# A change to a kernel

A Trainium2 kernel in Tile. Each change is traced through the code before it is run; then its result is given, and at the end why.

## The inputs

From the reference program:

~~~python
D_MODEL = 1024
BATCH = 1
SEQ = 1024
DEPTH = 2
N_EVEN = (DEPTH + 1) // 2
N_ODD = DEPTH // 2
ALPHA = (2 * DEPTH) ** 0.25
BETA = (8 * DEPTH) ** -0.25
LN_EPS = 1e-5
SC_WIDTH = D_MODEL
SC_KERNEL = 3
SSM_INNER = D_MODEL
SSM_HEADDIM = 64
SSM_HEADS = SSM_INNER // SSM_HEADDIM
SSM_GROUPS = 2
SSM_STATE = 128
SSM_CONV = 4
SSM_CHUNK = 128
SSM_XBC = SSM_INNER + 2 * SSM_GROUPS * SSM_STATE
MIX0_IN = 3 * SC_WIDTH + SSM_INNER + SSM_XBC + SSM_HEADS
MIX0_OUT = SC_WIDTH + SSM_INNER
FOX_HEADS = 16
FOX_HEADDIM = D_MODEL // FOX_HEADS
FOX_WIDTH = FOX_HEADS * FOX_HEADDIM
FOX_IN = 3 * FOX_WIDTH + FOX_HEADS
FOX_BLOCK = 128
D_FF = 2816
FFN_KERNEL = 3
kernel_name = 'hybrid_sconv_ssd_fox_deepnorm'
~~~

The reference program's inputs, by name, type and shape:

~~~text
x: float32 [1, 1024, 1024]
sc_ssm_w_in: float32 [1, 1024, 5648]
sc_conv_w: float32 [1, 3, 1024]
ssm_conv_w: float32 [1, 4, 1536]
ssm_conv_b: float32 [1, 1536]
ssm_dt_bias: float32 [1, 16]
ssm_a_log: float32 [1, 16]
ssm_d: float32 [1, 16]
ssm_norm_g: float32 [1, 1024]
sc_ssm_w_out: float32 [1, 2048, 1024]
fox_w_in: float32 [1, 1024, 3088]
fox_b_f: float32 [1, 16]
fox_w_out: float32 [1, 1024, 1024]
ffn_w_up: float32 [2, 1024, 5632]
ffn_conv_w: float32 [2, 3, 5632]
ffn_conv_b: float32 [2, 5632]
ffn_w_down: float32 [2, 2816, 1024]
ln_mix_g: float32 [2, 1024]
ln_mix_b: float32 [2, 1024]
ln_ffn_g: float32 [2, 1024]
ln_ffn_b: float32 [2, 1024]
~~~

## The kernel

This version passes the check below.

~~~python
import math
from contextlib import ExitStack
import concourse.bass as bass
import concourse.tile as tile
from concourse import mybir
from concourse._compat import with_exitstack
from concourse.masks import make_identity
F32 = mybir.dt.float32
F32R = mybir.dt.float32r
AF = mybir.ActivationFunctionType
ALU = mybir.AluOpType
PSUM = bass.MemoryType.PSUM
DRAM = bass.MemoryType.DRAM
P = 128
L = 1024
D = 1024
NT = L // P
KD = D // P
NH = 16
DFF = 2816
NFF = DFF // P
ALPHA = 4.0 ** 0.25
EPS = 1e-5
GF = 2
GO = 2
MASKED = 1e38
LAG = 1
FILL = 44
class Net:
    def __init__(self, ctx, tc, io):
        self.ctx, self.tc, self.nc, self.io = ctx, tc, tc.nc, io
        pool = lambda name, **k: ctx.enter_context(tc.tile_pool(name=name, **k))
        self.const = pool("const", bufs=1)
        self.xp = pool("xT", bufs=1)
        self.wp = pool("w", bufs=1)
        self.ps = pool("ps", bufs=1, space=PSUM)
        self.mm_next = 0
        self.low_engine = self.nc.vector
        self.dr = pool("dr", bufs=1, space=DRAM)
        self.small = pool("small", bufs=4)
        self.consts()
    def mm_ps(self, among=(0, 1, 2)):
        n = among[self.mm_next % len(among)]
        self.mm_next += len(among) > 1
        return self.ps.tile([P, L], F32, tag=f"mm{n}", name="mm")
    def sm_ps(self):
        return self.ps.tile([P, 512], F32, tag="sm", name="sm", bufs=2)
    def consts(self):
        nc, c, io = self.nc, self.const, self.io
        self.ident = c.tile([P, P], F32, name="ident")
        make_identity(nc, self.ident)
        self.tri = c.tile([P, P], F32, name="tri")
        nc.gpsimd.memset(self.tri, 1.0)
        nc.gpsimd.affine_select(out=self.tri, in_=self.tri, compare_op=ALU.is_ge, fill=0.0,
                                base=0, pattern=[[1, P]], channel_multiplier=-1)
        self.ones = c.tile([P, P], F32, name="ones")
        nc.gpsimd.memset(self.ones, 1.0)
        self.nhalf = c.tile([P, 16], F32, name="nhalf")
        nc.gpsimd.memset(self.nhalf, -0.5)
    def params(self):
        nc, c, io = self.nc, self.const, self.io
        def load(name, shape, src):
            t = c.tile(shape, F32, name=name)
            nc.sync.dma_start(t, src)
            return t
        self.ffn_cw = load("ffn_cw", [P, 2, 44, 3], io["ffn_conv_w"])
        self.ffn_cb = load("ffn_cb", [P, 2, 44], io["ffn_conv_b"])
        self.sc_cw = load("sc_cw", [P, 8, 3], io["sc_conv_w"])
        self.ssm_cw = load("ssm_cw", [P, 12, 4], io["ssm_conv_w"])
        self.ssm_cb = load("ssm_cb", [P, 12], io["ssm_conv_b"])
        self.norm_g = load("norm_g", [P, 8], io["ssm_norm_g"])
        row = lambda a: a.broadcast_to([P, a.shape[-1]])
        self.dt_bias = load("dt_bias", [P, NH], row(io["ssm_dt_bias"]))
        self.a_log = load("a_log", [P, NH], row(io["ssm_a_log"]))
        self.d_skip = load("d_skip", [P, NH], row(io["ssm_d"]))
        self.b_f = load("b_f", [P, NH], row(io["fox_b_f"]))
    def split(self, high, low, src, engine=None):
        self.nc.scalar.copy(high, src)
        (engine or self.nc.vector).tensor_sub(low, src, high.bitcast(F32))
    def weight(self, src, pool=None, bufs=2):
        raw = self.wp.tile([P, D], F32, tag="wraw", name="wraw", bufs=2)
        self.nc.sync.dma_start(raw, src)
        pool = pool or self.wp
        h = pool.tile([P, D], F32R, tag="wh", name="wh", bufs=bufs)
        l = pool.tile([P, D], F32R, tag="wl", name="wl", bufs=bufs)
        self.split(h, l, raw, self.low_engine)
        return h, l
    def new_xT(self):
        self.xh = self.xp.tile([P, KD, L], F32R, tag="xh", name="xh")
        self.xl = self.xp.tile([P, KD, L], F32R, tag="xl", name="xl")
        self.fresh = 3
    def project_steps(self, srcs, among=(0, 1, 2), each=48):
        nc = self.nc
        ws = [src if isinstance(src, tuple) else self.weight(src) for src in srcs]
        ps = [self.mm_ps(among) for _ in srcs]
        steps = [(k, t, n, half) for k in range(KD) for t in range(len(srcs)) for n in range(3) for half in range(2)]
        if len(srcs) == 1 and (self.fresh > 0 or len(among) == 1):
            self.fresh -= 1
            steps.sort(key=lambda s: s[3])
        for i, (k, t, n, half) in enumerate(steps):
            h, l = ws[t]
            w, x = ((h, self.xh), (h, self.xl), (l, self.xh))[n]
            hs = slice(half * 512, half * 512 + 512)
            nc.tensor.matmul(ps[t][:, hs], lhsT=w[:, k * P:(k + 1) * P], rhs=x[:, k, hs],
                             start=(k == 0 and n == 0), stop=(k == KD - 1 and n == 2))
            if i % each == each - 1:
                yield
        return ps
    def project(self, *srcs):
        steps = self.project_steps(srcs)
        while True:
            try:
                next(steps)
            except StopIteration as stop:
                return stop.value if len(srcs) > 1 else stop.value[0]
    def conv(self, out, ps, w, bias=None):
        nc = self.nc
        K = w.shape[-1]
        if bias is None:
            nc.scalar.activation(out, ps, AF.Copy, scale=w[:, K - 1:K])
        else:
            nc.scalar.activation(out, ps, AF.Identity, scale=w[:, K - 1:K], bias=bias)
        for s in range(1, K):
            nc.vector.scalar_tensor_tensor(out=out[:, s:], in0=ps[:, :L - s], scalar=w[:, K - 1 - s:K - s],
                                           in1=out[:, s:], op0=ALU.mult, op1=ALU.add)
    def down(self, ys, ws, evac):
        nc = self.nc
        for i in range(NT):
            ts = slice(i * P, (i + 1) * P)
            ps = self.mm_ps()
            for j, ((yh, yl), (wh, wl)) in enumerate(zip(ys, ws)):
                for n, (y, w) in enumerate(((yh, wh), (yh, wl), (yl, wh))):
                    for half in range(2):
                        hs = slice(half * 512, half * 512 + 512)
                        nc.tensor.matmul(ps[:, hs], lhsT=y[:, ts], rhs=w[:, hs],
                                         start=(j == 0 and n == 0), stop=(j == len(ys) - 1 and n == 2))
            evac(i, ps)
    def log1p_exp_neg_abs(self, x, tmp):
        nc, V = self.nc, self.nc.vector
        e, d, z, p = tmp
        nc.scalar.activation(e, x, AF.Abs)
        nc.scalar.activation(e, e, AF.Exp, scale=-1.0)
        V.tensor_scalar_add(d, e, 2.0)
        V.reciprocal(d, d)
        V.tensor_mul(d, d, e)
        V.tensor_mul(z, d, d)
        V.tensor_scalar_mul(p, z, 1.0 / 17)
        for c in (15, 13, 11, 9, 7, 5, 3):
            V.scalar_tensor_tensor(out=p, in0=p, scalar=1.0 / c, in1=z, op0=ALU.add, op1=ALU.mult)
        V.scalar_tensor_tensor(out=p, in0=p, scalar=1.0, in1=d, op0=ALU.add, op1=ALU.mult)
        return p
    def inv_sqrt(self, out, var, n):
        v = self.small.tile([P, n], F32, tag="isq", name="isq")
        self.nc.vector.tensor_scalar_add(v, var, EPS)
        self.nc.gpsimd.tensor_tensor(out, v, self.nhalf[:, :n], op=ALU.pow)
    def thin_weight(self, src):
        nc = self.nc
        raw = self.wp.tile([P, KD, P], F32, tag="wraw", name="wraw", bufs=2)
        nc.gpsimd.memset(raw, 0.0)
        nc.sync.dma_start(raw[:, :, :NH], src)
        h = self.wp.tile([P, D], F32R, tag="wh", name="wh", bufs=2)
        l = self.wp.tile([P, D], F32R, tag="wl", name="wl", bufs=2)
        self.split(h, l, raw.rearrange("p k c -> p (k c)"))
        return h, l
    def token_major_16(self, ps, t):
        nc = self.nc
        nc.scalar.copy(t[:NH], ps[:NH])
        tp = self.sm_ps()
        for i in range(NT):
            nc.tensor.transpose(tp[:, i * NH:(i + 1) * NH], t[:NH, i * P:(i + 1) * P], self.ident[:NH, :NH])
        return tp
    def ln_params(self, pool, g, b):
        lg = pool.tile([P, D], F32, name="lng")
        lb = pool.tile([P, D], F32, name="lnb")
        self.nc.sync.dma_start(lg, g.broadcast_to([P, D]))
        self.nc.sync.dma_start(lb, b.broadcast_to([P, D]))
        return lg, lb
    def layer_norm(self, r, rsum, lg, lb, junk):
        nc, V = self.nc, self.nc.vector
        t = lambda name: self.small.tile([P, 1], F32, tag=name, name=name)
        nm, sq, rs = t("nm"), t("sq"), t("rs")
        V.tensor_scalar_mul(nm, rsum, -1.0 / D)
        nc.scalar.activation(junk, r, AF.Square, bias=nm, accum_out=sq)
        V.scalar_tensor_tensor(out=r, in0=r, scalar=nm, in1=lg, op0=ALU.add, op1=ALU.mult)
        V.tensor_scalar(sq, sq, 1.0 / D, EPS, op0=ALU.mult, op1=ALU.add)
        nc.gpsimd.tensor_tensor(rs, sq, self.nhalf[:, :1], op=ALU.pow)
        V.scalar_tensor_tensor(out=r, in0=r, scalar=rs, in1=lb, op0=ALU.mult, op1=ALU.add)
    def to_xT(self, i, r):
        nc = self.nc
        ts = slice(i * P, (i + 1) * P)
        for q in range(2):
            ps = self.sm_ps()
            for k in range(4):
                nc.tensor.transpose(ps[:, k * P:(k + 1) * P], r[:, (4 * q + k) * P:(4 * q + k + 1) * P], self.ident)
            ks = slice(4 * q, 4 * q + 4)
            self.split(self.xh[:, ks, ts], self.xl[:, ks, ts], ps.rearrange("p (k t) -> p k t", k=4))
    def ffn(self, layer, r, last):
        nc, tc, io = self.nc, self.tc, self.io
        xh, xl = self.xh, self.xl
        with tc.tile_pool(name=f"ffn{layer}", bufs=1) as fp:
            lg, lb = self.ln_params(fp, io["ln_ffn_g"][layer], io["ln_ffn_b"][layer])
            junk = fp.tile([P, D], F32, tag="ug", name="junk", bufs=4)
            rsum = self.small.tile([P, NT], F32, tag="rsum", name="rsum", bufs=1)
            def up(j):
                t = []
                for c in (j, NFF + j):
                    ps = self.project(io["ffn_w_up"][layer, c])
                    a = fp.tile([P, L], F32, tag="ug", name="ug", bufs=4)
                    self.conv(a, ps, self.ffn_cw[:, layer, c], self.ffn_cb[:, layer, c:c + 1])
                    t.append(a)
                u, g = t
                nc.scalar.activation(g, g, AF.Silu)
                nc.vector.tensor_mul(u, u, g)
                h = fp.tile([P, L], F32R, tag="hh", name="hh", bufs=GF + 2)
                l = fp.tile([P, L], F32R, tag="hl", name="hl", bufs=GF + 2)
                self.split(h, l, u)
                return h, l
            ys = []
            for g in range(0, NFF, GF):
                first, final = g == 0, g + GF == NFF
                while len(ys) < (NFF if g + 2 * GF >= NFF else g + GF + 1):
                    ys.append(up(len(ys)))
                ws = [self.weight(io["ffn_w_down"][layer, j], fp, GF + 1) for j in range(g, g + GF)]
                if final and not last:
                    self.new_xT()
                def evac(i, ps):
                    nc.vector.scalar_tensor_tensor(out=r[i], in0=r[i], scalar=ALPHA if first else 1.0, in1=ps,
                                                   op0=ALU.mult, op1=ALU.add,
                                                   **({"accum_out": rsum[:, i:i + 1]} if final else {}))
                    if final:
                        self.layer_norm(r[i], rsum[:, i:i + 1], lg, lb, junk)
                        if last:
                            nc.sync.dma_start(io["out"][i * P:(i + 1) * P, :], r[i])
                        else:
                            self.to_xT(i, r[i])
                self.down(ys[g:g + GF], ws, evac)
    def mixer0(self):
        nc, tc, io = self.nc, self.tc, self.io
        V = nc.vector
        win = io["sc_ssm_w_in"]
        self.new_xT()
        self.fresh = 0
        first = []
        for k in range(KD):
            if k < 2:
                first.append(self.weight(win[32 + k]))
            raw = self.rp.tile([P, L], F32, tag=f"r{k}", name="xraw")
            nc.sync.dma_start(raw, io["xT"][k])
            self.split(self.xh[:, k, :], self.xl[:, k, :], raw)
        ya_d = self.dr.tile([8, P, L], F32, name="ya_d")
        acs_d = self.dr.tile([P, P], F32, name="acs_d")
        u_d = self.dr.tile([8, P, L], F32, name="u_d")
        with ExitStack() as s1:
            cq = s1.enter_context(tc.tile_pool(name="cq", bufs=1))
            xs = [self.rp.tile([P, D], F32, tag=f"r{c}", name=f"xs{c}") for c in range(NT)]
            with ExitStack() as s2:
                sp = s2.enter_context(tc.tile_pool(name="ssd", bufs=1))
                started = self.project(*first)
                self.params()
                sm = lambda name: sp.tile([P, P], F32, name=name)
                chead = lambda a: a.rearrange("p (c h) -> p c h", h=NH)
                over_c = lambda a: a.unsqueeze(1).broadcast_to([P, NT, NH])
                dps = self.token_major_16(self.project(self.thin_weight(io["sc_ssm_w_dt"])), cq.tile([P, L], F32, tag="cv", name="t16", bufs=2))
                dtr, dt, dta = sm("dtr"), sm("dt"), sm("dta")
                V.tensor_add(chead(dtr), chead(dps[:, :P]), over_c(self.dt_bias))
                lp = self.log1p_exp_neg_abs(dtr, [sm(n) for n in ("e", "d", "z", "p")])
                V.tensor_scalar_max(dtr, dtr, 0.0)
                V.scalar_tensor_tensor(out=dt, in0=lp, scalar=2.0, in1=dtr, op0=ALU.mult, op1=ALU.add)
                ea = self.small.tile([P, NH], F32, tag="ea", name="ea", bufs=1)
                nc.scalar.activation(ea, self.a_log, AF.Exp)
                V.scalar_tensor_tensor(out=chead(dta), in0=chead(dt), scalar=-1.0, in1=over_c(ea),
                                       op0=ALU.mult, op1=ALU.mult)
                aps = self.sm_ps()
                nc.tensor.matmul(aps[:, :P], lhsT=self.tri, rhs=dta, start=True, stop=True)
                acs, eacs, cd, dtd = sm("acs"), sm("eacs"), sm("cd"), sm("dtd")
                V.tensor_copy(acs, aps[:, :P])
                nc.scalar.activation(eacs, aps[:, :P], AF.Exp)
                tps = self.sm_ps()
                nc.tensor.matmul(tps[:, :P], lhsT=self.ones, rhs=dta, start=True, stop=True)
                nc.scalar.activation(cd, tps[:, :P], AF.Exp)
                V.tensor_sub(dtd, tps[:, :P], acs)
                nc.scalar.activation(dtd, dtd, AF.Exp)
                V.tensor_mul(dtd, dtd, dt)
                rps = self.sm_ps()
                nc.tensor.transpose(rps[:, :P], acs, self.ident)
                acsT = sm("acsT")
                V.tensor_copy(acsT, rps[:, :P])
                nc.sync.dma_start(acs_d, acsT)
                bch, cch, btok = [], [], []
                for j in range(12):
                    ps = started[j] if j < 2 else self.project(win[32 + j])
                    if j < 8:
                        a = cq.tile([P, L], F32, tag="cv", name="cv", bufs=2)
                    else:
                        a = sp.tile([P, L], F32, name=f"bc{j}")
                        (bch if j < 10 else cch).append(a)
                    self.conv(a, ps, self.ssm_cw[:, j], self.ssm_cb[:, j:j + 1])
                    nc.scalar.activation(a, a, AF.Silu)
                    if j >= 10:
                        continue
                    if j >= 8:
                        b = sp.tile([P, L], F32, name=f"btok{j - 8}")
                        btok.append(b)
                    for q in range(2):
                        tp = self.sm_ps()
                        for c in range(4):
                            nc.tensor.transpose(tp[:, c * P:(c + 1) * P], a[:, (4 * q + c) * P:(4 * q + c + 1) * P], self.ident)
                        if j >= 8:
                            nc.scalar.copy(b[:, q * 512:q * 512 + 512], tp)
                        else:
                            for c in range(4):
                                nc.scalar.copy(xs[4 * q + c][:, j * P:(j + 1) * P], tp[:, c * P:(c + 1) * P])
                state = [None, None]
                def ssd(c, g):
                    cs = slice(c * P, (c + 1) * P)
                    gs = slice(g * 512, g * 512 + 512)
                    hs = slice(c * NH + g * 8, c * NH + g * 8 + 8)
                    heads = lambda a: a.rearrange("p (h d) -> p h d", h=8)
                    per_head = lambda a, n: a[:, hs].unsqueeze(2).broadcast_to([P, 8, n])
                    xc = xs[c][:, gs]
                    R = sp.tile([P, L], F32, tag="R", name="R", bufs=3)
                    nc.sync.dma_start(R, acs_d[hs, :].rearrange("h t -> (h t)").unsqueeze(0).broadcast_to([P, L]))
                    for h in range(8):
                        V.tensor_scalar(R[:, h * P:(h + 1) * P], R[:, h * P:(h + 1) * P],
                                        acs[:, hs.start + h:hs.start + h + 1], 0.0, op0=ALU.subtract, op1=ALU.min)
                    nc.scalar.activation(R, R, AF.Exp)
                    cps = self.sm_ps()
                    nc.tensor.matmul(cps[:, :P], lhsT=bch[g][:, cs], rhs=cch[g][:, cs], start=True, stop=True)
                    cb = sp.tile([P, P], F32, tag="cb", name="cb", bufs=2)
                    V.tensor_mul(cb, cps[:, :P], self.tri)
                    V.tensor_mul(heads(R), heads(R), cb.unsqueeze(1).broadcast_to([P, 8, P]))
                    xdt = sp.tile([P, 512], F32, tag="xdt", name="xdt", bufs=2)
                    V.tensor_mul(heads(xdt), heads(xc), per_head(dt, 64))
                    yps = self.sm_ps()
                    for h in range(8):
                        nc.tensor.matmul(yps[:, h * 64:(h + 1) * 64], lhsT=R[:, h * P:(h + 1) * P],
                                         rhs=xdt[:, h * 64:(h + 1) * 64], start=True, stop=True)
                    if c < NT - 1:
                        xdd = sp.tile([P, 512], F32, tag="xdd", name="xdd", bufs=2)
                        V.tensor_mul(heads(xdd), heads(xc), per_head(dtd, 64))
                        sps = self.sm_ps()
                        nc.tensor.matmul(sps, lhsT=btok[g][:, cs], rhs=xdd, start=True, stop=True)
                    V.tensor_mul(heads(xc), heads(xc), self.d_skip[:, g * 8:g * 8 + 8].unsqueeze(2).broadcast_to([P, 8, 64]))
                    V.tensor_add(xc, xc, yps)
                    if c > 0:
                        ops = self.sm_ps()
                        nc.tensor.matmul(ops, lhsT=cch[g][:, cs], rhs=state[g], start=True, stop=True)
                        yo = sp.tile([P, 512], F32, tag="yo", name="yo", bufs=2)
                        V.tensor_mul(heads(yo), heads(ops), per_head(eacs, 64))
                        V.tensor_add(xc, xc, yo)
                    if c < NT - 1:
                        S = sp.tile([P, 512], F32, tag=f"S{g}", name=f"S{g}", bufs=2)
                        if c == 0:
                            V.tensor_copy(S, sps)
                        else:
                            V.tensor_mul(heads(S), heads(state[g]), per_head(cd, 64))
                            V.tensor_add(S, S, sps)
                        state[g] = S
                for j in range(8):
                    ps = self.project(win[8 + j])
                    cc = cq.tile([P, L], F32, tag="cv", name="cv", bufs=2)
                    nc.scalar.copy(cc, ps)
                    ps = self.project(win[16 + j])
                    V.tensor_mul(cc, cc, ps)
                    q = cq.tile([P, L], F32, tag="q", name="q", bufs=2)
                    self.conv(q, cc, self.sc_cw[:, j])
                    ps = self.project(win[j])
                    V.tensor_mul(q, q, ps)
                    nc.sync.dma_start(ya_d[j], q)
                    for g in range(2):
                        ssd(j, g)
            qps = self.sm_ps()
            for j in range(8):
                ps = self.project(win[24 + j])
                u = cq.tile([P, L], F32, tag="cv", name="u", bufs=2)
                nc.scalar.activation(u, ps, AF.Silu)
                for q in range(2):
                    tp = self.sm_ps()
                    hs = slice(q * 512, q * 512 + 512)
                    for c in range(4):
                        nc.tensor.transpose(tp[:, c * P:(c + 1) * P], xs[4 * q + c][:, j * P:(j + 1) * P], self.ident)
                    V.tensor_mul(u[:, hs], u[:, hs], tp)
                nc.sync.dma_start(u_d[j], u)
                sq = cq.tile([P, L], F32, tag="q", name="sq", bufs=2)
                nc.scalar.activation(sq, u, AF.Square)
                for i in range(NT):
                    nc.tensor.matmul(qps[:, j * 8 + i:j * 8 + i + 1], lhsT=sq[:, i * P:(i + 1) * P],
                                     rhs=self.ones[:, 0:1], start=True, stop=True)
            ms = self.small.tile([P, 16], F32, tag="ms", name="ms", bufs=1)
            V.tensor_reduce(out=ms.rearrange("p (g i) -> p g i", g=2),
                            in_=qps[:, :64].rearrange("p (g j i) -> p g i j", g=2, j=4),
                            axis=mybir.AxisListType.X, op=ALU.add)
            V.tensor_scalar_mul(ms, ms, 1.0 / 512)
            rstd = self.const.tile([P, 16], F32, name="rstd")
            self.inv_sqrt(rstd, ms, 16)
            r = [self.rp.tile([P, D], F32, tag=f"r{i}", name=f"r{i}") for i in range(NT)]
            for i in range(NT):
                nc.sync.dma_start(r[i], io["x"][i * P:(i + 1) * P, :])
            op = s1.enter_context(tc.tile_pool(name="op", bufs=1))
            lg, lb = self.ln_params(op, io["ln_mix_g"][0], io["ln_mix_b"][0])
            junk = cq.tile([P, D], F32, tag="q", name="junk", bufs=2)
            rsum = self.small.tile([P, NT], F32, tag="rsum", name="rsum", bufs=1)
            for g0 in range(0, 16, GO):
                ys, ws = [], []
                for j in range(g0, g0 + GO):
                    h = op.tile([P, L], F32R, tag="yh", name="yh", bufs=GO + 1)
                    l = op.tile([P, L], F32R, tag="yl", name="yl", bufs=GO + 1)
                    raw = op.tile([P, L], F32, tag="yr", name="yr", bufs=2)
                    nc.sync.dma_start(raw, ya_d[j] if j < 8 else u_d[j - 8])
                    if j < 8:
                        self.split(h, l, raw)
                    else:
                        gcol = self.norm_g[:, j - 8:j - 7]
                        nc.scalar.activation(h, raw, AF.Copy, scale=gcol)
                        V.scalar_tensor_tensor(out=l, in0=raw, scalar=gcol, in1=h.bitcast(F32),
                                               op0=ALU.mult, op1=ALU.subtract)
                    ys.append((h, l))
                    ws.append(self.weight(io["sc_ssm_w_out"][j], op, GO + 1))
                if g0 + GO == 16:
                    self.new_xT()
                def evac(i, ps):
                    if g0 == 0:
                        V.scalar_tensor_tensor(out=r[i], in0=r[i], scalar=ALPHA, in1=ps, op0=ALU.mult, op1=ALU.add)
                    elif g0 < 8:
                        V.tensor_add(r[i], r[i], ps)
                    else:
                        k = (g0 - 8) // 4 * 8 + i
                        V.scalar_tensor_tensor(out=r[i], in0=ps, scalar=rstd[:, k:k + 1], in1=r[i],
                                               op0=ALU.mult, op1=ALU.add,
                                               **({"accum_out": rsum[:, i:i + 1]} if g0 + GO == 16 else {}))
                    if g0 + GO == 16:
                        self.layer_norm(r[i], rsum[:, i:i + 1], lg, lb, junk)
                        self.to_xT(i, r[i])
                self.down(ys, ws, evac)
        return r
    def attention(self, r_in):
        nc, tc, io = self.nc, self.tc, self.io
        V = nc.vector
        win = io["fox_w_in"]
        x_d = self.x_d = self.dr.tile([L, D], F32, name="x_d")
        o_d = self.o_d = self.dr.tile([8, P, L], F32, name="o_d")
        cum_d = self.dr.tile([NH, NT, P], F32, name="cum_d")
        for i in range(NT):
            nc.sync.dma_start(x_d[i * P:(i + 1) * P, :], r_in[i])
        with tc.tile_pool(name="fox", bufs=1) as fp:
            scratch = [t[:, n * P:(n + 1) * P] for t in
                       [self.rp.tile([P, L], F32, tag=f"r{k}", name="scratch") for k in (6, 7)] for n in range(5)]
            tmp = scratch.pop
            mask = tmp()
            nc.gpsimd.memset(mask, 0.0)
            nc.gpsimd.affine_select(out=mask, in_=mask, compare_op=ALU.is_ge, fill=MASKED,
                                    base=0, pattern=[[-1, P]], channel_multiplier=1)
            maskr = fp.tile([P, P], F32R, name="maskr")
            V.tensor_copy(maskr, mask)
            identr = fp.tile([P, P], F32R, name="identr")
            V.tensor_copy(identr, self.ident)
            fps = self.token_major_16(self.project(self.thin_weight(io["fox_w_f"])), self.rp.tile([P, L], F32, tag="r5", name="t16"))
            fl = tmp()
            chead = lambda a: a.rearrange("p (c h) -> p c h", h=NH)
            V.tensor_add(chead(fl), chead(fps[:, :P]), self.b_f.unsqueeze(1).broadcast_to([P, NT, NH]))
            lp = self.log1p_exp_neg_abs(fl, [tmp() for _ in range(4)])
            V.tensor_scalar_min(fl, fl, 0.0)
            lf = tmp()
            V.scalar_tensor_tensor(out=lf, in0=lp, scalar=-2.0, in1=fl, op0=ALU.mult, op1=ALU.add)
            cps = self.sm_ps()
            for i in range(NT):
                for j in range(i + 1):
                    nc.tensor.matmul(cps[:, i * NH:(i + 1) * NH], lhsT=self.tri if j == i else self.ones,
                                     rhs=lf[:, j * NH:(j + 1) * NH], start=(j == 0), stop=(j == i))
            cum = tmp()
            V.tensor_copy(cum, cps[:, :P])
            tps = self.sm_ps()
            nc.tensor.transpose(tps[:, :P], cum, self.ident)
            cumT = tmp()
            V.tensor_copy(cumT, tps[:, :P])
            for i in range(NT):
                nc.sync.dma_start(cum_d[:, i, :], cumT[i * NH:(i + 1) * NH, :])
            half = [slice(0, 512), slice(512, L)]
            sides = [(slice(0, 64), slice(64, P)), (slice(64, P), slice(0, 64))]
            heads = {}
            def qkv(pr):
                pv, = yield from self.project_steps((win[16 + pr],), (0,), 4)
                vc = fp.tile([P, L], F32, tag="vc", name="vc", bufs=1)
                v = fp.tile([P, NT, 2, P], F32R, tag="v", name="v", bufs=2)
                for h in half:
                    nc.scalar.copy(vc[:, h], pv[:, h])
                yield
                tp = self.mm_ps((0,))
                for c in range(NT):
                    nc.tensor.transpose(tp[:, c * P:(c + 1) * P], vc[:, c * P:(c + 1) * P], self.ident)
                tv = tp.rearrange("p (c e d) -> p c e d", c=NT, e=2)
                for e in range(2):
                    self.split(v[:, :, e, 0:64], v[:, :, e, 64:128], tv[:, :, e, :])
                yield
                pk, = yield from self.project_steps((win[8 + pr],), (0,), 4)
                kl = fp.tile([P, L], F32R, tag="kl", name="kl", bufs=2)
                kh = [fp.tile([P, L], F32R, tag="kh", name="kh", bufs=3) for _ in range(2)]
                for h in half:
                    for e, (a, b) in enumerate(sides):
                        self.split(kh[e][a, h], kl[a, h], pk[a, h])
                        nc.scalar.copy(kh[e][b, h], pk[a, h])
                yield
                pq, = yield from self.project_steps((win[pr],), (0,), 4)
                q = [fp.tile([P, L], F32R, tag="q", name="q", bufs=3) for _ in range(2)]
                for h in half:
                    for e, (a, b) in enumerate(sides):
                        nc.scalar.activation(q[e][a, h], pq[a, h], AF.Copy, scale=-0.125)
                        V.scalar_tensor_tensor(out=q[e][b, h], in0=pq[a, h], scalar=-0.125, in1=q[e][a, h].bitcast(F32),
                                               op0=ALU.mult, op1=ALU.subtract)
                heads[pr] = q, kh, kl, v
            ring = {}
            def rotating(name, slots):
                n = ring[name] = ring.get(name, -1) + 1
                pool, tag = slots[n % len(slots)]
                return pool.tile([P, L], F32, tag=tag, name=name)
            bias, probs, out = {}, {}, {}
            def scores(pr, e, i):
                q, kh, kl, _ = heads[pr]
                n = (i + 1) * P
                ts = slice(i * P, n)
                es = slice(e * 64, e * 64 + 64)
                if i == 0:
                    cb = bias[pr, e] = rotating("cb", [(self.rp, "r7"), (fp, "cb1")])
                    nc.sync.dma_start(cb, cum_d[2 * pr + e].rearrange("c t -> (c t)").unsqueeze(0).broadcast_to([P, L]))
                cb = bias[pr, e]
                sps = self.mm_ps((1, 2))
                for m, (a, k) in enumerate(((q[e], kh[e]), (q[e][es], kl[es]))):
                    for b in range(0, n, 512):
                        bs = slice(b, min(b + 512, n))
                        nc.tensor.matmul(sps[:, bs], lhsT=a[:, ts], rhs=k[:, bs], start=(m == 0),
                                         stop=(m == 1 and bs.stop < n))
                nc.tensor.matmul(sps[:, ts], lhsT=identr, rhs=maskr, start=False, stop=True)
                s = probs[pr, e, i] = rotating("s", [(self.rp, "r4"), (self.rp, "r5"), (fp, "s2")])
                mn = self.small.tile([P, 1], F32, tag="mn", name="mn")
                V.tensor_tensor_reduce(out=s[:, :n], in0=sps[:, :n], in1=cb[:, :n], op0=ALU.add,
                                       op1=ALU.min, scale=1.0, scalar=3e38, accum_out=mn)
                sm = self.small.tile([P, 1], F32, tag="sum", name="sum")
                nc.scalar.activation(s[:, :n], s[:, :n], AF.Exp, scale=-1.0, bias=mn, accum_out=sm)
                V.reciprocal(sm, sm)
                V.tensor_scalar_mul(s[:, :n], s[:, :n], sm)
            def weigh(pr, e, i):
                g = i // 2
                if i % 2 == 0:
                    out[pr, e, g] = [self.rp.tile([P, 4, 256], F32R, tag=f"r{n}", name="p") if g % 2 == 0 else
                                     fp.tile([P, 4, 256], F32R, tag="p", name="p", bufs=4)
                                     for n in range(2 * (g // 2 + 1))]
                pt, s = out[pr, e, g], probs.pop((pr, e, i))
                for b in range(0, i + 1, 4):
                    m = min(4, i + 1 - b)
                    tp = self.sm_ps()
                    for c in range(m):
                        nc.tensor.transpose(tp[:, c * P:(c + 1) * P], s[:, (b + c) * P:(b + c + 1) * P], self.ident)
                    tv = tp[:, :m * P].rearrange("p (c t) -> p c t", c=m)
                    cs = slice(i % 2 * P, i % 2 * P + P)
                    self.split(pt[b // 2][:, :m, cs], pt[b // 2 + 1][:, :m, cs], tv)
            def values(pr, e, g):
                v = heads[pr][3]
                pt = out.pop((pr, e, g))
                if (e, g) == (0, 0):
                    out[pr] = self.rp.tile([P, L], F32, tag="r6", name="o")
                o = out[pr]
                ops = self.sm_ps()
                for j in range(2 * g + 2):
                    cs = slice(P if j == 2 * g + 1 else 0, 256)
                    for m in range(2):
                        nc.tensor.matmul(ops[:, cs], lhsT=v[:, j, e, :], rhs=pt[j // 4 * 2 + m][:, j % 4, cs],
                                         start=(j == 0 and m == 0), stop=(j == 2 * g + 1 and m == 1))
                ot = fp.tile([64, 256], F32, tag="ot", name="ot", bufs=2)
                nc.scalar.copy(ot, ops[64:128, :256])
                V.tensor_add(o[e * 64:e * 64 + 64, g * 256:g * 256 + 256], ops[0:64, :256], ot)
                if (e, g) == (1, 3):
                    nc.sync.dma_start(o_d[pr], out.pop(pr))
            for _ in qkv(0):
                pass
            items = [(pr, e, i) for pr in range(8) for e in range(2) for i in range(NT)]
            filler, done, owed = None, 0, 0.0
            for n in range(len(items) + LAG + 1):
                if n < len(items):
                    pr, e, i = items[n]
                    if (e, i) == (0, 0):
                        for _ in filler or ():
                            pass
                        filler = qkv(pr + 1) if pr < 7 else iter(())
                    scores(*items[n])
                    owed += FILL * (i + 1) / 72
                    while owed >= 1:
                        next(filler, None)
                        owed -= 1
                if 0 <= n - LAG < len(items):
                    weigh(*items[n - LAG])
                if n > LAG and items[n - LAG - 1][2] % 2:
                    pr, e, i = items[n - LAG - 1]
                    values(pr, e, i // 2)
    def mixer1_out(self):
        nc, tc, io = self.nc, self.tc, self.io
        V = nc.vector
        x_d, o_d = self.x_d, self.o_d
        r = [self.rp.tile([P, D], F32, tag=f"r{i}", name=f"r{i}") for i in range(NT)]
        for i in range(NT):
            nc.sync.dma_start(r[i], x_d[i * P:(i + 1) * P, :])
        with tc.tile_pool(name="op2", bufs=1) as op:
            lg, lb = self.ln_params(op, io["ln_mix_g"][1], io["ln_mix_b"][1])
            junk = op.tile([P, D], F32, name="junk")
            rsum = self.small.tile([P, NT], F32, tag="rsum", name="rsum", bufs=1)
            for g0 in range(0, 8, GO):
                ys, ws = [], []
                for j in range(g0, g0 + GO):
                    h = op.tile([P, L], F32R, tag="yh", name="yh", bufs=GO + 1)
                    l = op.tile([P, L], F32R, tag="yl", name="yl", bufs=GO + 1)
                    raw = op.tile([P, L], F32, tag="yr", name="yr", bufs=2)
                    nc.sync.dma_start(raw, o_d[j])
                    self.split(h, l, raw)
                    ys.append((h, l))
                    ws.append(self.weight(io["fox_w_out"][j], op, GO + 1))
                if g0 + GO == 8:
                    self.new_xT()
                def evac(i, ps):
                    V.scalar_tensor_tensor(out=r[i], in0=r[i], scalar=ALPHA if g0 == 0 else 1.0, in1=ps,
                                           op0=ALU.mult, op1=ALU.add,
                                           **({"accum_out": rsum[:, i:i + 1]} if g0 + GO == 8 else {}))
                    if g0 + GO == 8:
                        self.layer_norm(r[i], rsum[:, i:i + 1], lg, lb, junk)
                        self.to_xT(i, r[i])
                self.down(ys, ws, evac)
        return r
    def run(self):
        self.rp = self.ctx.enter_context(self.tc.tile_pool(name="r", bufs=1))
        r = self.mixer0()
        self.ffn(0, r, False)
        self.attention(r)
        r = self.mixer1_out()
        self.ffn(1, r, True)
@with_exitstack
def trunk(ctx, tc, io):
    Net(ctx, tc, io).run()
def _inputs(a):
    import numpy as np
    c = np.ascontiguousarray
    cols = lambda w: c(w.reshape(8, P, -1, P).transpose(2, 1, 0, 3).reshape(-1, P, D))
    rows = lambda w: c(w.reshape(-1, P, w.shape[-1]))
    by_ch = lambda w: c(w.reshape(-1, w.shape[-1] // P, P).transpose(2, 1, 0))
    thin = lambda w: c(w.reshape(8, P, NH).transpose(1, 0, 2))
    x = a["x"][0]
    w0, w1 = a["sc_ssm_w_in"][0], a["fox_w_in"][0]
    return {
        "x": c(x),
        "xT": c(x.T.reshape(8, P, L)),
        "sc_ssm_w_in": cols(w0[:, :5632]),
        "sc_ssm_w_dt": thin(w0[:, 5632:]),
        "sc_conv_w": by_ch(a["sc_conv_w"][0]),
        "ssm_conv_w": by_ch(a["ssm_conv_w"][0]),
        "ssm_conv_b": c(a["ssm_conv_b"][0].reshape(12, P).T),
        "ssm_dt_bias": c(a["ssm_dt_bias"]),
        "ssm_a_log": c(a["ssm_a_log"]),
        "ssm_d": c(a["ssm_d"]),
        "ssm_norm_g": c(a["ssm_norm_g"][0].reshape(8, P).T),
        "sc_ssm_w_out": rows(a["sc_ssm_w_out"][0]),
        "fox_w_in": cols(w1[:, :3072]),
        "fox_w_f": thin(w1[:, 3072:]),
        "fox_b_f": c(a["fox_b_f"]),
        "fox_w_out": rows(a["fox_w_out"][0]),
        "ffn_w_up": c(np.stack([cols(w) for w in a["ffn_w_up"]])),
        "ffn_conv_w": c(np.stack([by_ch(w) for w in a["ffn_conv_w"]], 1)),
        "ffn_conv_b": c(a["ffn_conv_b"].reshape(2, 44, P).transpose(2, 0, 1)),
        "ffn_w_down": c(np.stack([rows(w) for w in a["ffn_w_down"]])),
        "ln_mix_g": c(a["ln_mix_g"][:, None]),
        "ln_mix_b": c(a["ln_mix_b"][:, None]),
        "ln_ffn_g": c(a["ln_ffn_g"][:, None]),
        "ln_ffn_b": c(a["ln_ffn_b"][:, None]),
    }
def build(arrays):
    import concourse.bacc as bacc
    nc = bacc.Bacc("TRN2", target_bir_lowering=False, num_devices=1)
    io = {n: nc.dram_tensor(f"in_{n}", a.shape, mybir.dt.from_np(a.dtype), kind="ExternalInput").ap()
          for n, a in arrays.items()}
    io["out"] = nc.dram_tensor("out", (L, D), F32, kind="ExternalOutput").ap()
    with tile.TileContext(nc) as tc:
        trunk(tc, io)
    return nc
def kernel(**inputs):
    import numpy as np
    from concourse.bass_utils import run_bass_kernel_spmd
    arrays = _inputs({n: np.asarray(a) for n, a in inputs.items()})
    nc = build(arrays)
    r = run_bass_kernel_spmd(nc, [{f"in_{n}": a for n, a in arrays.items()}], core_ids=[0])
    return r.results[0]["out"].reshape(1, L, D)
~~~

## The check

Each version is built for the chip and then run in the instruction-level simulator with its race detector on. The run must end, and the outputs must be finite and agree with the reference within bounds. A version can fail by a data race, a semaphore race, a deadlock, NaN or inf, wrong values, a read of memory that it has not written, or a refusal by the build. The simulator fills memory that was never written with NaN and refuses most reads of bytes that still belong to an earlier tile. Tile gives a tile its slot at its first write; tiles of one tag take their slots in the order in which the code first writes them, while other ready work may be reordered; a deadlock over slots is found when the kernel is built.

## Change 1, to the kernel above

~~~diff
--- before.py
+++ after.py
@@ -24,8 +24,9 @@
 GF = 2
 GO = 2
 MASKED = 1e38
-LAG = 1
-FILL = 44
+LAG = 2
+FILL = 36
+LEAD = 0
 class Net:
     def __init__(self, ctx, tc, io):
         self.ctx, self.tc, self.nc, self.io = ctx, tc, tc.nc, io
@@ -478,41 +479,73 @@
             half = [slice(0, 512), slice(512, L)]
             sides = [(slice(0, 64), slice(64, P)), (slice(64, P), slice(0, 64))]
             heads = {}
-            def qkv(pr):
-                pv, = yield from self.project_steps((win[16 + pr],), (0,), 4)
-                vc = fp.tile([P, L], F32, tag="vc", name="vc", bufs=1)
-                v = fp.tile([P, NT, 2, P], F32R, tag="v", name="v", bufs=2)
-                for h in half:
-                    nc.scalar.copy(vc[:, h], pv[:, h])
-                yield
-                tp = self.mm_ps((0,))
-                for c in range(NT):
-                    nc.tensor.transpose(tp[:, c * P:(c + 1) * P], vc[:, c * P:(c + 1) * P], self.ident)
-                tv = tp.rearrange("p (c e d) -> p c e d", c=NT, e=2)
-                for e in range(2):
-                    self.split(v[:, :, e, 0:64], v[:, :, e, 64:128], tv[:, :, e, :])
-                yield
-                pk, = yield from self.project_steps((win[8 + pr],), (0,), 4)
-                kl = fp.tile([P, L], F32R, tag="kl", name="kl", bufs=2)
-                kh = [fp.tile([P, L], F32R, tag="kh", name="kh", bufs=3) for _ in range(2)]
-                for h in half:
-                    for e, (a, b) in enumerate(sides):
-                        self.split(kh[e][a, h], kl[a, h], pk[a, h])
-                        nc.scalar.copy(kh[e][b, h], pk[a, h])
-                yield
-                pq, = yield from self.project_steps((win[pr],), (0,), 4)
-                q = [fp.tile([P, L], F32R, tag="q", name="q", bufs=3) for _ in range(2)]
-                for h in half:
-                    for e, (a, b) in enumerate(sides):
-                        nc.scalar.activation(q[e][a, h], pq[a, h], AF.Copy, scale=-0.125)
-                        V.scalar_tensor_tensor(out=q[e][b, h], in0=pq[a, h], scalar=-0.125, in1=q[e][a, h].bitcast(F32),
+            tiles, places = {}, [self.mm_ps((0,))[:, h] for h in half]
+            def evacuations(pr, kind, n):
+                h, ps = half[n], places[n]
+                if n == 0:
+                    if kind == "v":
+                        tiles["vc"] = fp.tile([P, L], F32, tag="vc", name="vc", bufs=1)
+                        tiles["v"] = fp.tile([P, NT, 2, P], F32R, tag="v", name="v", bufs=2)
+                    elif kind == "k":
+                        tiles["kl"] = fp.tile([P, L], F32R, tag="kl", name="kl", bufs=2)
+                        tiles["kh"] = [fp.tile([P, L], F32R, tag="kh", name="kh", bufs=4) for _ in range(2)]
+                    else:
+                        tiles["q"] = [fp.tile([P, L], F32R, tag="q", name="q", bufs=3) for _ in range(2)]
+                if kind == "v":
+                    vc, v = tiles["vc"], tiles["v"]
+                    nc.scalar.copy(vc[:, h], ps)
+                    yield
+                    for c in range(4):
+                        nc.tensor.transpose(ps[:, c * P:(c + 1) * P], vc[:, (4 * n + c) * P:(4 * n + c + 1) * P], self.ident)
+                    tv = ps.rearrange("p (c e d) -> p c e d", c=4, e=2)
+                    for e in range(2):
+                        yield
+                        self.split(v[:, 4 * n:4 * n + 4, e, 0:64], v[:, 4 * n:4 * n + 4, e, 64:128], tv[:, :, e, :])
+                    return
+                for e, (a, b) in enumerate(sides):
+                    if kind == "k":
+                        kh, kl = tiles["kh"][e], tiles["kl"]
+                        self.split(kh[a, h], kl[a, h], ps[a])
+                        nc.scalar.copy(kh[b, h], ps[a])
+                    else:
+                        q = tiles["q"][e]
+                        nc.scalar.activation(q[a, h], ps[a], AF.Copy, scale=-0.125)
+                        V.scalar_tensor_tensor(out=q[b, h], in0=ps[a], scalar=-0.125, in1=q[a, h].bitcast(F32),
                                                op0=ALU.mult, op1=ALU.subtract)
-                heads[pr] = q, kh, kl, v
+                    if e == 0:
+                        yield
+                if kind == "q" and n == 1:
+                    heads[pr] = tiles["q"], tiles["kh"], tiles["kl"], tiles["v"]
+            def projections():
+                work = [(pr, kind, base + pr) for pr in range(8) for kind, base in (("v", 16), ("k", 8), ("q", 0))]
+                ready, pending = self.weight(win[work[0][2]]), iter(())
+                for u, (pr, kind, _) in enumerate(work):
+                    w, ready = ready, None
+                    for n in range(2):
+                        for m in range(KD * 3):
+                            k, t = divmod(m, 3)
+                            a, x = ((w[0], self.xh), (w[0], self.xl), (w[1], self.xh))[t]
+                            nc.tensor.matmul(places[n], lhsT=a[:, k * P:(k + 1) * P], rhs=x[:, k, half[n]],
+                                             start=(m == 0), stop=(m == KD * 3 - 1))
+                            if m % 4 == 3:
+                                next(pending, None)
+                                yield
+                            if m == 12 and n == 0 and u + 1 < len(work):
+                                ready = self.weight(win[work[u + 1][2]])
+                        for _ in pending:
+                            pass
+                        pending = evacuations(pr, kind, n)
+                for _ in pending:
+                    yield
             ring = {}
             def rotating(name, slots):
                 n = ring[name] = ring.get(name, -1) + 1
                 pool, tag = slots[n % len(slots)]
                 return pool.tile([P, L], F32, tag=tag, name=name)
+            banks = [t[:, h] for t in [self.mm_ps((n,)) for n in (1, 2)] for h in half]
+            def next_bank():
+                banks.append(banks.pop(0))
+                return banks[-1]
             bias, probs, out = {}, {}, {}
             def scores(pr, e, i):
                 q, kh, kl, _ = heads[pr]
@@ -523,17 +556,18 @@
                     cb = bias[pr, e] = rotating("cb", [(self.rp, "r7"), (fp, "cb1")])
                     nc.sync.dma_start(cb, cum_d[2 * pr + e].rearrange("c t -> (c t)").unsqueeze(0).broadcast_to([P, L]))
                 cb = bias[pr, e]
-                sps = self.mm_ps((1, 2))
+                parts = [(slice(b, min(b + 512, n)), next_bank()) for b in range(0, n, 512)]
                 for m, (a, k) in enumerate(((q[e], kh[e]), (q[e][es], kl[es]))):
-                    for b in range(0, n, 512):
-                        bs = slice(b, min(b + 512, n))
-                        nc.tensor.matmul(sps[:, bs], lhsT=a[:, ts], rhs=k[:, bs], start=(m == 0),
+                    for bs, ps in parts:
+                        nc.tensor.matmul(ps[:, :bs.stop - bs.start], lhsT=a[:, ts], rhs=k[:, bs], start=(m == 0),
                                          stop=(m == 1 and bs.stop < n))
-                nc.tensor.matmul(sps[:, ts], lhsT=identr, rhs=maskr, start=False, stop=True)
+                w = ts.start % 512
+                nc.tensor.matmul(parts[-1][1][:, w:w + P], lhsT=identr, rhs=maskr, start=False, stop=True)
                 s = probs[pr, e, i] = rotating("s", [(self.rp, "r4"), (self.rp, "r5"), (fp, "s2")])
                 mn = self.small.tile([P, 1], F32, tag="mn", name="mn")
-                V.tensor_tensor_reduce(out=s[:, :n], in0=sps[:, :n], in1=cb[:, :n], op0=ALU.add,
-                                       op1=ALU.min, scale=1.0, scalar=3e38, accum_out=mn)
+                for bs, ps in parts:
+                    V.tensor_tensor_reduce(out=s[:, bs], in0=ps[:, :bs.stop - bs.start], in1=cb[:, bs], op0=ALU.add,
+                                           op1=ALU.min, scale=1.0, scalar=mn if bs.start else 3e38, accum_out=mn)
                 sm = self.small.tile([P, 1], F32, tag="sum", name="sum")
                 nc.scalar.activation(s[:, :n], s[:, :n], AF.Exp, scale=-1.0, bias=mn, accum_out=sm)
                 V.reciprocal(sm, sm)
@@ -570,17 +604,13 @@
                 V.tensor_add(o[e * 64:e * 64 + 64, g * 256:g * 256 + 256], ops[0:64, :256], ot)
                 if (e, g) == (1, 3):
                     nc.sync.dma_start(o_d[pr], out.pop(pr))
-            for _ in qkv(0):
-                pass
             items = [(pr, e, i) for pr in range(8) for e in range(2) for i in range(NT)]
-            filler, done, owed = None, 0, 0.0
+            filler, owed = projections(), LEAD
             for n in range(len(items) + LAG + 1):
                 if n < len(items):
                     pr, e, i = items[n]
-                    if (e, i) == (0, 0):
-                        for _ in filler or ():
-                            pass
-                        filler = qkv(pr + 1) if pr < 7 else iter(())
+                    while pr not in heads:
+                        next(filler, None)
                     scores(*items[n])
                     owed += FILL * (i + 1) / 72
                     while owed >= 1:
~~~

### Trace

1. The hunks in order.
 - Constants: `LAG` goes 1 to 2, `FILL` 44 to 36, and `LEAD = 0` is new.
 - `qkv` is replaced by `evacuations` and `projections`, which use PSUM tag `mm0` through `places` and SBUF tags `vc`, `v`, `kl`, `kh` (bufs 3 to 4), `q`, `wh`, `wl`, `wraw`.
 - `banks` and `next_bank` hold tags `mm1` and `mm2` as four half views.
 - `scores` writes its product into `parts`, one bank per 512 columns, and chains the minimum through `mn`.
 - The driving loop drops the per-pair drain and pulls `projections()` until `pr in heads`.

2. Pacing. The question is whether `heads[pr]` exists when `scores` reads it.
 - Each half has 24 matmuls and a yield at every fourth, so 6 yields; a pair has 3 × 2 × 6 = 36.
 - The evacuation of q, half 1, advances at the next unit's first two yields. `heads[0]` is therefore set in call 38.
 - Each side adds 36 × 36 / 72 = 18, so a pair adds 36 calls, and (i+1)/2 is exact in floating point. After pair 0 the count is 74, the call that sets `heads[1]`.
 - For pair 7 it is 38 + 252 = 290. The generator yields 288 times in its units and once in the last loop; call 290 sets `heads[7]` and ends it.
 - `while pr not in heads` terminates every time, and `tiles["v"]` is replaced only after `heads[pr]` has taken the old one.

3. Score slots with `LAG = 2`. `s` rotates over r4, r5 and s2. Item n reuses the slot of item n−3, whose `weigh` was issued in trip n−1. Three slots suffice. The `p` tiles keep their order: g = 0 is consumed by `values` in trip 4, before g = 2's first `weigh` at item 4 in trip 6. That is sound.

4. `kh`, `q`, `v`. With `kh` bufs 4, two pairs fit. With `q` bufs 3, pair 1's second q tile needs pair 0's first, whose last reader is `scores(0, 0, 7)`. That is issued by trip 7, after 18 calls of the pair; the q evacuation begins about 28 calls in. The slot is free in program order. `v` of pair pr+1 reuses the slot of pair pr−1, whose last `values` is issued at trip 2 of pair pr. The first `v` write comes at about the fifth call, in trip 3. Nothing blocks there.

5. `scores` banks. `banks = [t[:, h] for t in [self.mm_ps((n,)) for n in (1, 2)] for h in half]`: the inner list calls `mm_ps` once for each n, so there is one tile per tag and two views of each. A [128, 1024] fp32 tile is 4096 bytes per partition, two banks, so each view is one bank. Item i = 3 has n = 512 and one part; i = 4 has n = 640 and parts of 512 and 128. For i = 4, `w` = 0, so the mask lands in columns 0 to 127 of the second part, the diagonal block. Each bank's group begins with `start=(m == 0)` and has no other group open in it. The second reduction takes `scalar=mn` as its starting value and writes `mn` again, which continues the minimum. Each reduction has a single PSUM input, which the Trainium skill's PSUM page allows VectorE.

6. `places`. The line is `places = [self.mm_ps((0,))[:, h] for h in half]`. Here the call to `mm_ps` stands inside the comprehension over `half`, unlike `banks`. It runs twice, and each run executes `self.ps.tile([P, L], F32, tag="mm0", name="mm")`. Two tiles exist: A, of which `places[0]` is columns 0 to 511, and B, of which `places[1]` is columns 512 to 1023. Pool `ps` has `bufs=1`, so tag `mm0` has one slot.

7. Can A and B take turns in that slot? By hand:
 - Unit 0 (v of pair 0), n = 0: the first matmul writes A, and A takes the slot.
 - Unit 0, n = 1: the first matmul writes `places[1]`, B's first write. B needs A's slot.
 - A is released only after all its accessors. These include evacuation of half 0 and also unit 1, n = 0, unit 2, n = 0, and so on to unit 23, because the same view `places[0]` is reused in all 24 units.
 So B waits for A's last access, in unit 23.

8. Could reordering run all of A's accesses before B's? Each unit's weights come from `self.weight`, tags `wh` and `wl` with `bufs=2`. Unit 2's weights need the slots of unit 0's, whose readers include unit 0's n = 1 matmuls, which write B. So A's matmuls of unit 2 wait for weight slots, those wait for B's matmuls of unit 0, and those wait for A to be released. The circle is closed and does not depend on engine timing. A second circle exists through data: `v` has bufs 2 and is written from both halves, so pair 2's writes depend on pair 0's `values`, which read what B would have produced.

9. Could the slot not matter because A and B use disjoint halves? The slot is the unit of allocation, sized to the whole [128, 1024] tile; the views' columns play no part. The removed `qkv` took a fresh `mm0` tile for each projection and finished with it before the next, so one slot was enough. That lifetime is gone.

10. Remaining places. The removed drain loop carried no semaphore waits of its own. The in-place transposes into `ps` follow the copy to `vc`, a tracked dependency. The partition views `ps[a]` start at 0 or 64. None of these fails ahead of step 8.

11. Weighing. The double tile on a one-slot tag is certain on every schedule and comes up when slots are assigned, before any instruction is simulated. The pacing, the score banks and the q, kh and v slots hold by themselves. The forecast is a slot deadlock found while building: B waits for A's release, and A's later writes wait for B.

Verdict before the run: it deadlocks (chance of passing: 4 in 100).

### Result

The version deadlocked.

~~~text
DeadlockException: Deadlock detected!
Tile mm_9593 (needed by I-9632, InstMatmult from kernel.py::528) is waiting for a slot of tag 'mm0' of pool 'ps' (bufs=1); all of that tag's slots are held by mm_9592.
Tile wh_9689 (needed by I-9691, InstTensorCopy from kernel.py::79) is waiting for a slot of tag 'wh' (without tag= or offset=, a tile's tag is its name) of pool 'w' (bufs=2); all of that tag's slots are held by wh_9598, wh_9617.
Tile wraw_9854 (needed by I-9855, InstDMACopy from kernel.py::83) is waiting for a slot of tag 'wraw' (without tag= or offset=, a tile's tag is its name) of pool 'w' (bufs=2); all of that tag's slots are held by wraw_9687, wraw_9758.
Tile cb_10426 (needed by I-10427, InstDMACopy from kernel.py::557) is waiting for a slot of tag 'r7' of pool 'r' (bufs=1); all of that tag's slots are held by cb_9817.
Tile cb_10775 (needed by I-10776, InstDMACopy from kernel.py::557) is waiting for a slot of tag 'cb1' of pool 'fox' (bufs=1); all of that tag's slots are held by cb_10098.
If the tiles on a line above must be live at the same time, raise bufs= for their tag or give some of them another tag.
  line 714, in kernel: nc = build(arrays)
  line 707, in build: with tile.TileContext(nc) as tc:
~~~

## Trying a fix

Steps 6 to 8 found this fault: `mm_9593` (first write I-9632) and `mm_9592` are its tiles B and A, with `mm0` at bufs=1. The repair must create one tile and take both halves from it, as `banks` does; the `wh`, `wraw` and `cb` waits likely follow.

~~~diff
--- before.py
+++ after.py
@@ -480,5 +480,5 @@
             sides = [(slice(0, 64), slice(64, P)), (slice(64, P), slice(0, 64))]
             heads = {}
-            tiles, places = {}, [self.mm_ps((0,))[:, h] for h in half]
+            tiles, places = {}, [t[:, h] for t in [self.mm_ps((0,))] for h in half]
             def evacuations(pr, kind, n):
                 h, ps = half[n], places[n]
~~~

One tile now owns the `mm0` slot, so no first write waits for its release, and PSUM stays at eight banks. Each half is one bank, and its evacuation is drained before the next unit writes it. New risks are the pointer `scalar=mn` sharing its tile with `accum_out`, and SBUF: the counted total with four `kh` buffers comes to just under 208 KiB per partition. Both look sound, so a pass is likely. Chance of passing: 87 in 100.

The patched version passed the check.

The run confirms that one `mm0` tile with two views removes the deadlock. The try's "no first write waits for its release" holds only within `attention`: `down` in `mixer1_out` takes fresh `mm0` tiles, and the first of them does wait for that release, which comes once the last projection is evacuated. The patch cures the fault for the check; it was not run on a chip. It adds no order and gives up no part of the change. The lag, the four `kh` buffers, the score banks and the chained minimum passed together, and none was tested alone. No other printed line shows the same slip, since `banks` already makes one tile per tag.

## Why change 1 failed

The deciding rule is Tile's: a tag with one slot serves a second tile only after every accessor of the first has finished, whichever columns the accessors use. The one slot comes from `bufs=1` on pool `ps` in the code. Before the change the removed `qkv` was safe because it took a fresh tile for each projection and finished with it before taking the next.

On a chip. The build stops while the instructions are being ordered, so no program exists and nothing reaches a chip.

The trace in hindsight. Steps 6 to 8 decided it. Step 2's counts hold on recount: 24 units of 12 yields give 288; the last evacuation, of q with one inner yield, is resumed first in call 289 and yields, and call 290 sets `heads[7]`.

Step 4's "about the fifth call, in trip 3" is false for the first `v` write. `heads[0]` takes 38 calls, and pair 1's first v evacuation starts at call 43, the fifth after, in trip 3 (0.5 + 1 + 1.5 + 2), but that call only copies into `vc`. The first split into `v` comes two resumptions later, at the seventh call, in trip 4.

Step 4's "after 18 calls of the pair" is false too: `scores(0, 0, 7)` is issued after 14 calls, because the last 4 of the 18 are made later in trip 7. Both errors are on the safe side, so the step's conclusion stands. The first result left the lag, `kh` and score-bank steps untested; the patched version ran all of them and passed.

To carry over. When a change keeps pool tiles for a whole loop instead of taking a fresh one each time, count how often the allocating call runs, inside a comprehension too, and compare the tiles of each tag that must be live together with `bufs`; slicing different halves does not make two tiles share a slot.
